# A change to a kernel

A Trainium2 kernel in Tile. Each change is traced through the code before it is run; then its result is given, and at the end why.

## The inputs

From the reference program:

~~~python
D_MODEL = 1024
BATCH = 1
SEQ = 1024
DEPTH = 1
HEAD_DIM = 64
ATTN_HEADS = 8
ATTN_W = ATTN_HEADS * HEAD_DIM
CONV_W = 256
MEM_HEADS = 4
MEM_W = MEM_HEADS * HEAD_DIM
MIX_W = ATTN_W + CONV_W + MEM_W
N_MEM = 256
DILATED_PATTERNS = ((128, 1), (512, 4), (2048, 16))
ROPE_THETA = 500000.0
ROT_DIM = HEAD_DIM // 4
CONV_K = 31
FFN_CONV_K = 3
D_FF = 2816
IN_COLS = 3 * ATTN_W + 2 * CONV_W + MEM_W
SPLITS = (ATTN_W, 2 * ATTN_W, 3 * ATTN_W, 3 * ATTN_W + 2 * CONV_W)
NORM_EPS = 1e-6
NEG_INF = -1e30
GRID_W = 64
CTX_LEN = 256
ROPE_THETA_2 = 10000.0
F32 = jnp.float32
A_HEADS = 4
A_QK = HEAD_DIM
A_V = 2 * HEAD_DIM
A_QBLOCK = 128
B_HEADS = 4
B_DK = HEAD_DIM // 2
B_DV = HEAD_DIM
B_GATE_RANK = 16
B_GATE_TAU = 16.0
B_CHUNK = 64
C_HEADS = 4
C_DH = HEAD_DIM
NA_ROWS = 8
NA_COLS = 16
A_WIDTH = A_HEADS * A_V
B_WIDTH = B_HEADS * B_DV
C_WIDTH = C_HEADS * C_DH
MIX_WIDTH = A_WIDTH + B_WIDTH + C_WIDTH
IN_WIDTH = sum(IN_SIZES)
N_GROUPS = 4
EXPERTS_PER_GROUP = 8
TOP_K = 2
def setup_inputs(seed=0):
    out = dict(first_inputs(seed))
    for name, value in second_inputs(seed + 1).items():
        if name != "x":
            out[name + "_2"] = value
    return out
def setup_inputs(seed=0):
    import zlib
    import numpy as np
    out = dict(_drawn_inputs(seed))
    spreads = {}
    factors = {'mix_norm_g': 5.757,
     'mem_norm_g': 8.0,
     'q_norm_g': 8.0,
     'k_norm_g': 8.0,
     'mq_norm_g': 8.0,
     'mk_norm_g': 8.0,
     'conv_dw_b': 4.134,
     'conv_ln_g': 5.199,
     'conv_ln_b': 6.263,
     'ffn_norm_g': 3.53,
     'ffn_dw_b': 3.458,
     'b_mod_2': 2.802,
     'norm1_g_2': 8.0,
     'norm2_g_2': 5.651,
     'diff_lambda_2': 4.728,
     'diff_sub_g_2': 43.133,
     'gla_w_decay_2': 3.892,
     'gla_b_decay_2': 8.0,
     'gla_norm_g_2': 8.0,
     'na_rel_bias_2': 64.0,
     'b_router_group_2': 8.0,
     'b_router_expert_2': 27.761,
     'final_g_2': 8.823}
    for name, (base, spread) in spreads.items():
        noise = np.random.default_rng([zlib.crc32(name.encode()), seed]).standard_normal(out[name].shape)
        drawn = base * np.exp(spread * noise) if base else spread * noise
        out[name] = jnp.asarray(drawn.astype(out[name].dtype))
    for name, factor in factors.items():
        out[name] = (out[name] * factor).astype(out[name].dtype)
    return out
~~~

## The kernel

This version passes the check below. Parts that the changes do not touch are left out, as marked.

~~~python
import math
from contextlib import ExitStack
import numpy as np
import concourse.bass as bass
import concourse.tile as tile
from concourse import mybir
from concourse.masks import make_identity
FT = mybir.dt.float32
FR = mybir.dt.float32r
BF = mybir.dt.bfloat16
I32 = mybir.dt.int32
AF = mybir.ActivationFunctionType
# ... lines 13 to 15 left out
P = 128
S = 1024
D = 1024
NT = S // P
# ... lines 20 to 97 left out
def build(tc, A, out, dbg=None, upto=99):
    nc = tc.nc
    H = mk_helpers(nc)
    L, R = "left", "right"
# ... lines 102 to 187 left out
    for t in range(NT):
# ... lines 189 to 193 left out
    proj(A["w_in"], 1024, 512, xh, xl, range(NT), v_c)
# ... lines 195 to 207 left out
    posi = c1p.tile([P, NT], I32, name="posi")
    with nc.allow_non_contiguous_dma(reason="positions by token tile"):
        nc.sync.dma_start(posi, A["positions"].rearrange("(t p) -> p t", p=P))
    posf = c1p.tile([P, NT], FT, name="posf")
    nc.vector.tensor_copy(posf, posi)
    cosT = c1p.tile([P, NT, 8], FT, name="cosT")
    sinT = c1p.tile([P, NT, 8], FT, name="sinT")
    ang = pre.tile([P, NT, 8], FT, name="ang", bufs=1)
# ... lines 216 to 221 left out
    for dst, off in ((sinT, 0.0), (cosT, 0.25)):
        nr = pre.tile([P, NT, 8], FT, name="nr", bufs=1)
        nc.vector.tensor_scalar(nr, ang, float(1 / (2 * math.pi)), off, OP.mult, OP.add)
        nc.vector.tensor_scalar(nr, nr, RND, RND, OP.add, OP.subtract)
        rr = pre.tile([P, NT, 8], FT, name="rr", bufs=1)
# ... lines 227 to 234 left out
    for n in ("q_norm_g", "k_norm_g"):
        rotC[n] = c1p.tile([P, NT, 2, 8], FT, name="rotC" + n[0])
        rotS[n] = c1p.tile([P, NT, 2, 8], FT, name="rotS" + n[0])
        sh = [P, NT, 8]
# ... lines 239 to 273 left out
    with nc.allow_non_contiguous_dma(reason="per-channel scalars"):
        for f in range(2):
            nc.sync.dma_start(cw[:, f], A["conv_dw_w"][:, f * P:(f + 1) * P].rearrange("k c -> c k"))
        for tl, nm in ((cb, "conv_dw_b"), (lng, "conv_ln_g"), (lnb, "conv_ln_b")):
            nc.sync.dma_start(tl, A[nm].rearrange("(f c) -> c f", c=P))
# ... lines 279 to 385 left out
    proj(A["w_in"], 512, 512, xh, xl, range(NT), k_c)
    proj(A["w_in"], 0, 512, xh, xl, range(NT), q_c)
    more_taps(31)
    proj(A["w_in"], 2048, 256, xh, xl, range(NT), qm_c)
# ... lines 390 to 632 left out
    hres = [resp.tile([P, D], FT, name=f"hres{t}") for t in reversed(range(NT))][::-1]
# ... lines 634 to 664 left out
    for n in range(2):
# ... lines 666 to 671 left out
        if n == 0:
            for t in range(NT):
# ... lines 674 to 683 left out
    for t in range(NT):
# ... lines 685 to 702 left out
    for t in range(NT):
# ... lines 704 to 711 left out
    for t in range(NT):
# ... lines 713 to 786 left out
    def ffn_down(parts, after=None):
        for t in range(NT):
# ... lines 789 to 860 left out
    if upto <= 3:
        for t in range(NT):
# ... lines 863 to 909 left out
    rC = qkap.tile([P, NT, 64], FT, name="rC")
    rS = qkap.tile([P, NT, 64], FT, name="rS")
# ... lines 912 to 1039 left out
    T2 = S + L2
# ... lines 1041 to 1044 left out
    scr_m2 = tc.dram_tile([NT, P, 4, P], FT, name="scr_m2")
# ... lines 1046 to 1052 left out
    kk = [[kap.tile([P, T2], FR, name=f"kk{h}{m}") for m in range(2)] for h in range(4)]
# ... lines 1054 to 1060 left out
    def linear():
# ... lines 1062 to 1073 left out
        bb = gl1.tile([P, 2, T2], FT, name="bb")
        with ExitStack() as p:
            gz = p.enter_context(tc.tile_pool(name="gz", bufs=1, side=R, reuse_waits="tile"))
            gT = gz.tile([32, T2], FT, name="gT")
            nc.sync.dma_start(gT, scr_g)
            seg = gz.tile([P, T2], FT, name="seg")
            nc.sync.dma_start(seg, A["c_seg"])
            za = gz.tile([P, 2, T2], FT, name="za")
# ... lines 1082 to 1095 left out
        for hp in range(2):
# ... lines 1097 to 1099 left out
            k2 = gl1.tile([P, T2], FT, name="k2")
# ... lines 1101 to 1118 left out
            ks = gl1.tile([P, T2], FT, name="ks")
# ... lines 1120 to 1234 left out
    def neighbourhood():
# ... lines 1236 to 1252 left out
        for hp in range(2):
            qn = n2.tile([P, S], FT, name="qn", bufs=1)
            kn = n2.tile([P, T2], FT, name="kn", bufs=1)
# ... lines 1256 to 1318 left out
    def keys():
        for h in range(4):
            raw = n2.tile([P, T2], FT, name="kraw", bufs=1)
# ... lines 1322 to 1340 left out
    d1 = pA.enter_context(tc.tile_pool(name="d1", bufs=1, side=R, reuse_waits="tile"))
# ... lines 1342 to 1347 left out
    S5 = aS.tile([P, 2, T2], FT, name="S5")
    O1 = aO.tile([P, 4, P], FT, name="O1")
    va = d1.tile([P, NTK, 512], FT, name="va")
# ... lines 1351 to 1354 left out
    gsB = d1.tile([P, P], FT, name="gsB")
# ... lines 1356 to 1358 left out
    l2 = d1.tile([P, 2], FT, name="l2")
# ... lines 1360 to 1363 left out
    nlam = d1.tile([P, 1], FT, name="nlam")
    nc.vector.tensor_tensor(nlam, l2[:, 1:2], l2[:, 0:1], OP.subtract)
    nc.vector.tensor_scalar(nlam, nlam, -LAM0, None, OP.add)
    ql = [d1.tile([P, 4, P], FR, name=f"ql{m}") for m in range(2)]
# ... lines 1368 to 1383 left out
    ent = w1p.tile([P, NT, 2, 2], I32, name="ent")
    rws = w1p.tile([P, NT, 2], I32, name="rws")
    nc.sync.dma_start(rws, A["c_rows"].rearrange("p (t k) -> p t k", k=2))
    nc.vector.tensor_copy(ent[:, :, :, 0], rws)
    run = w1p.tile([P, NT + 1, 32], BF, name="run")
# ... lines 1389 to 1411 left out
    lgs = w1p.tile([P, NT, 36], FT, name="lgs")
# ... lines 1413 to 1437 left out
        oh = w2p.tile([P, 2, n, 32], FT, name="oh", bufs=1)
        cd = w2p.tile([P, n, 32], FT, name="cd", bufs=1)
        for k, (v, m) in enumerate(((v1, mn1), (v2, mn2))):
            nc.vector.tensor_reduce(v, el, AX.X, OP.max)
            nc.vector.tensor_tensor(cd, el, wide(v, 32), OP.is_equal)
            yield
            nc.vector.scalar_tensor_tensor(cd, cd, -99.0, i32, OP.mult, OP.add)
            nc.vector.tensor_reduce(m, cd, AX.X, OP.min)
            yield
            nc.vector.tensor_tensor(oh[:, k], cd, wide(m, 32), OP.is_equal)
            if k == 0:
                nc.vector.scalar_tensor_tensor(el, oh[:, 0], -3e30, el, OP.mult, OP.add)
                yield
        nc.vector.tensor_tensor(dd, v2, v1, OP.subtract)
        nc.scalar.activation(dd, dd, AF.Exp)
        cc = w2p.tile([P, n, 32], BF, name="cc", bufs=1)
        nc.vector.tensor_tensor(cc, oh[:, 0], oh[:, 1], OP.add)
        yield
        for t in range(n):
            nc.vector.tensor_tensor(run[:, a + t + 1], run[:, a + t], cc[:, t], OP.add)
            if t % 3 == 2:
                yield
        nc.vector.tensor_scalar(w1, dd, 1.0, None, OP.add)
        nc.vector.reciprocal(w1, w1)
        yield
        pc = aT.tile([P, 512], FT, name="at")[:, :n * 32]
        nc.tensor.matmul(pc, tri[:, :P], cc, start=True, stop=False)
        nc.tensor.matmul(pc, tri[:, P:], run[:, a:b], start=False, stop=True)
        pv = pc.rearrange("p (n e) -> p n e", e=32)
        nc.vector.tensor_tensor(ent[:, a:b, 0, 1].bitcast(FT), w1, den, OP.mult)
        nc.vector.tensor_tensor(w1, w1, dd, OP.mult)
        nc.vector.tensor_tensor(ent[:, a:b, 1, 1].bitcast(FT), w1, den, OP.mult)
        yield
        sli = w2p.tile([P, 2, n], I32, name="sli", bufs=1)
        for k, m in enumerate((mn1, mn2)):
            nc.vector.tensor_tensor(oh[:, k], oh[:, k], pv, OP.mult)
            nc.vector.tensor_reduce(p_, oh[:, k], AX.X, OP.add)
            nc.vector.scalar_tensor_tensor(s_, m, float(CAP), p_, OP.mult, OP.add)
            nc.vector.tensor_scalar(sli[:, k], s_, float(99 * CAP), None, OP.add)
            yield
            for t in range(n):
                st = nc.gpsimd.indirect_dma_start(out=tbl, out_offset=bass.IndirectOffsetOnAxis(ap=sli[:, k, t:t + 1], axis=0),
                                                  in_=ent[:, a + t, k], in_offset=None)
                for o in scat:
                    tc.declare_no_dep(st.ins, o.ins, reason="the slots are unique")
                scat.append(st)
            yield
    class Tile128:
        def __init__(self, t):
            self.t = t
            self.ts = slice(t * P, t * P + P)
        def begin(self):
            t = self.t
            qh = d1.tile([P, 2, 4, P], FR, name="qh")
            qf = qh.bitcast(FT)
            for m in range(2):
                qr = d1.tile([P, 4, P], FT, name="qr")
                for b in range(2):
                    nc.sync.dma_start(qr[64 * b:64 * b + 64], scr_qa[:, 64 * m:64 * m + 64, self.ts].rearrange("h d n -> d h n"))
                nc.scalar.copy(qh[:, m], qr)
                a = slice(64 * m, 64 * m + 64)
                nc.vector.tensor_tensor(ql[m][a], qr[a], qf[a, m], OP.subtract)
            self.qh = qh
            mr = w2p.tile([P, 4, P], FT, name="mr", bufs=1)
            nc.sync.dma_start(mr, scr_m2[t])
            self.bh = w2p.tile([P, 4, P], FR, name="bmh")
            self.bl = w2p.tile([P, 4, P], FR, name="bml")
            nc.scalar.copy(self.bh, mr)
            nc.gpsimd.tensor_tensor(self.bl, mr, self.bh.bitcast(FT), OP.subtract)
            self.ob = d2.tile([P, 4, P], FT, name="ob")
            self.st = d2.tile([P, 4, 8], FT, name="ast")
        def scores(self, h):
            if h == 0:
                self.begin()
            st = self.st
            mx, dn = st[:, h, 0:2], st[:, h, 2:4]
            pp = []
            for m in range(2):
                for o, n in (((0, 512), (512, 512), (1024, 256)) if m == 0 else ((0, 256), (256, 512), (768, 512))):
                    nc.tensor.matmul(S5[:, m, o:o + n], self.qh[:, m, h], kk[h][m][:, o:o + n], start=True, stop=False)
# ... lines 1518 to 1524 stand in the diff
            nc.vector.reciprocal(rc, dn)
            nc.vector.scalar_tensor_tensor(cc, rc[:, 1:2], nlam, dn[:, 0:1], OP.mult, OP.mult)
            nc.vector.scalar_tensor_tensor(pp[0], pp[1], cc, pp[0], OP.mult, OP.add)
            self.pp = pp[0]
        def values(self, h):
            p = self.pp
            parts = []
            def turn(b0):
                nb_ = min(4, NTK - b0)
                pt = aT.tile([P, 512], FT, name="at")
                for b in range(nb_):
                    nc.tensor.transpose(pt[:, b * P:b * P + P], p[:, (b0 + b) * P:(b0 + b) * P + P], idn)
                dT = d2.tile([P, 4, P], FT, name="dT", bufs=4)
                evac(0 if b0 == 8 else 1, dT[:, :nb_], pt[:, :nb_ * P].rearrange("p (b n) -> p b n", n=P))
                parts.append((b0, nb_, dT))
            def mul(i):
                b0, nb_, dT = parts[i]
                for b in range(nb_):
                    nc.tensor.matmul(O1[:, h], dT[:, b], va[:, b0 + b, h * P:h * P + P], start=(b0 + b == 0), stop=(b0 + b == NTK - 1))
                if i == 2:
                    nc.vector.tensor_scalar(self.ob[:, h], O1[:, h], self.st[:, h, 4:5], None, OP.mult)
            return [lambda: turn(0), lambda: turn(4), lambda: mul(0), lambda: turn(8), lambda: mul(1), lambda: mul(2)]
        def subnorm(self):
            ob = self.ob
            sq = d2.tile([P, 4, P], FT, name="dT", bufs=4)
            nc.scalar.activation(sq, ob, AF.Square)
            ss = d2.tile([P, 4], FT, name="ass")
            nc.vector.tensor_reduce(ss, sq, AX.X, OP.add)
            rs = d2.tile([P, 4], FT, name="ars")
            H.rsqrt(d2, rs, ss, 4, 1.0 / P, EPS)
            for h in range(4):
                nc.vector.scalar_tensor_tensor(ob[:, h], ob[:, h], rs[:, h:h + 1], gsB, OP.mult, OP.mult)
        def project(self):
            t = self.t
            ah = w2p.tile([P, 4, P], FR, name="dmh", bufs=1)
            al_ = w2p.tile([P, 4, P], FR, name="dml", bufs=1)
            self.xr = w2p.tile([P, D], FT, name="xr", bufs=1)
            nc.sync.dma_start(self.xr, scr_x[self.ts, :])
            def turned():
                pt = aT.tile([P, 512], FT, name="at")
                for h in range(4):
                    nc.tensor.transpose(pt[:, h * P:h * P + P], self.ob[:, h], idn)
                hi_lo(pt.rearrange("p (h n) -> p h n", h=4), ah, al_)
            def half(n):
                ns = slice(n * 512, n * 512 + 512)
                ps = aT.tile([P, 512], FT, name="at")
                for i, k in enumerate((4, 5, 6, 7, 0, 1, 2, 3)):
                    hi, lo = (ah[:, k], al_[:, k]) if k < 4 else (self.bh[:, k - 4], self.bl[:, k - 4])
                    wh, wl = wo[k]
                    nc.tensor.matmul(ps, hi, wh[:, ns], start=(i == 0), stop=False)
                    nc.tensor.matmul(ps, hi, wl[:, ns], start=False, stop=False)
                    nc.tensor.matmul(ps, lo, wh[:, ns], start=False, stop=(i == 7))
                nc.vector.tensor_tensor(self.xr[:, ns], ps, self.xr[:, ns], OP.add)
            def norm():
                nc.sync.dma_start(scr_x2[self.ts, :], self.xr)
                h2 = w2p.tile([P, D], FT, name="h2", bufs=1)
                rs = row_rms(h2, w2p, self.xr, "w2s")
                nc.vector.scalar_tensor_tensor(h2, self.xr, rs, a2B, OP.mult, OP.mult)
                nc.gpsimd.tensor_tensor(h2, h2, m3B, OP.add)
                nc.sync.dma_start(scr_h2[self.ts, :], h2)
                self.h2 = h2
            def logits():
                hT = w2p.tile([P, KT, P], FT, name="hT", bufs=1)
                for hf in range(2):
                    pt = aT.tile([P, 512], FT, name="at")
                    for j in range(4):
                        nc.tensor.transpose(pt[:, j * P:j * P + P], self.h2[:, (4 * hf + j) * P:(4 * hf + j + 1) * P], idn)
                    evac(1, hT[:, 4 * hf:4 * hf + 4], pt.rearrange("p (k n) -> p k n", k=4))
                self.hT = hT
            def router():
                lgp = aT.tile([P, 512], FT, name="at")[:, :36]
                for k in range(KT):
                    nc.tensor.matmul(lgp, self.hT[:, k], wr[:, k], start=(k == 0), stop=(k == KT - 1))
                nc.vector.tensor_tensor(lgs[:, t], lgp, rb, OP.add)
# ... lines 1599 to 1605 stand in the diff
    for i, (tl, h) in enumerate(units):
        va_steps = tl.values(h)
        if tl.t > 0 and h == 0:
            proj_steps[tl.t - 1] = tiles[tl.t - 1].project()
# ... lines 1610 to 1619 stand in the diff
                extra.pop(0)()
            if routing:
                next(routing, None)
        for fn in extra:
            fn()
        if h == 3:
# ... lines 1626 to 1631 stand in the diff
        pass
    tb = w2p.tile([P, D], FT, name="xr", bufs=1)[:NE, :2 * P].bitcast(I32).rearrange("e (p w) -> e p w", w=2)
    nc.sync.dma_start(tb, tbl.rearrange("(e j p) w -> e j p w", e=NE, p=P)[:, 0])
    tf = d2.tile([P, 4, P], FT, name="dT", bufs=4)[:NE, :2]
    nc.vector.tensor_copy(tf[:, 0], tb[:, :, 0])
    nc.vector.tensor_copy(tf[:, 1], tb[:, :, 1].bitcast(FT))
    pt = aT.tile([P, 512], FT, name="at")
    for k in range(2):
        nc.tensor.transpose(pt[:, k * NE:k * NE + NE], tf[:, k], idn[:NE, :NE])
    nc.vector.tensor_copy(rowsT, pt[:, :NE])
    nc.vector.tensor_copy(gateT, pt[:, NE:2 * NE])
    nc.vector.tensor_scalar(toksT, rowsT, 1, None, OP.logical_shift_right)
    pc = aT.tile([P, 512], FT, name="at")[:, :32]
    nc.tensor.matmul(pc, tri[:, P:], run[:, NT], start=True, stop=True)
    o1 = w1p.tile([1, 4, 32], FT, name="o1")
    cnt, nbk, end, one = (o1[:, i] for i in range(4))
    nc.vector.tensor_copy(cnt, pc[0:1])
    nc.vector.memset(nbk, 0.0)
    nc.vector.memset(one, 1.0)
    for k in range(1, 8):
        nc.vector.scalar_tensor_tensor(nbk, cnt, 128.0 * k, nbk, OP.is_gt, OP.add)
    nc.vector.tensor_tensor_scan(end, one, nbk, 0.0, OP.mult, OP.add)
    o2 = w2p.tile([P, D], FT, name="h2", bufs=1)[0:1, :960].rearrange("p (w i e) -> p w i e", w=2, e=32)
    nc.sync.dma_start(o2[:, 0].rearrange("p i e -> p (i e)"), A["c_blki"])
    bv3 = [1, 15, 32]
    nc.vector.tensor_tensor(o2[:, 1], end.unsqueeze(1).broadcast_to(bv3), o2[:, 0], OP.is_le)
    o3 = w1p.tile([1, 4, 15], FT, name="o3")
    nc.vector.tensor_reduce(o3[:, 0], o2[:, 1], AX.X, OP.add)
    nc.vector.tensor_tensor(o2[:, 1], o2[:, 1], nbk.unsqueeze(1).broadcast_to(bv3), OP.mult)
    nc.vector.tensor_reduce(o3[:, 1], o2[:, 1], AX.X, OP.add)
    nc.vector.tensor_tensor(o3[:, 2], o2[:, 0, :, 0], o3[:, 1], OP.subtract)
    nc.vector.scalar_tensor_tensor(o3[:, 3], o3[:, 0], 8.0, o3[:, 2], OP.mult, OP.add)
    nc.vector.tensor_copy(ov[:, 0:1], end[:, 31:32])
    nc.vector.tensor_scalar(ov[:, 1:16], o3[:, 0], 31.0, None, OP.min)
    nc.vector.tensor_scalar(ov[:, 16:31], o3[:, 3], 1.0, 255.0, OP.add, OP.min)
    dump("gateT", gateT)
    pA.close()
    pK.close()
    if upto <= 6:
        es.close()
        return
    pE = ExitStack()
    erp = pE.enter_context(tc.tile_pool(name="erp", bufs=8, side=L, reuse_waits="tile"))
    ewp = pE.enter_context(tc.tile_pool(name="ewp", bufs=4, side=R, reuse_waits="tile"))
    e1p = pE.enter_context(tc.tile_pool(name="e1p", bufs=1, side=R, reuse_waits="tile"))
    e2p = pE.enter_context(tc.tile_pool(name="e2p", bufs=2, side=R, reuse_waits="tile"))
    eps_ = pE.enter_context(tc.tile_pool(name="eps_", bufs=2, space=PSUM, reuse_waits="tile"))
    ept = pE.enter_context(tc.tile_pool(name="ept", bufs=2, space=PSUM, reuse_waits="tile"))
    m5B = e1p.tile([P, D], FT, name="m5B")
    nc.sync.dma_start(m5B, bcast(scr_mod[5][0], D))
    WU, WD = A["w_expert_up_2"], A["w_expert_down_2"]
    def gather(idx):
        xe = e2p.tile([P, D], FT, name="xe")
        nc.gpsimd.memset(xe, 0.0)
        nc.gpsimd.indirect_dma_start(out=xe, out_offset=None, in_=scr_h2, in_offset=bass.IndirectOffsetOnAxis(ap=idx, axis=0),
                                     bounds_check=S - 1, oob_is_err=False)
        return xe
    def put(idx, ysb):
        nc.gpsimd.indirect_dma_start(out=scr_y, out_offset=bass.IndirectOffsetOnAxis(ap=idx, axis=0), in_=ysb, in_offset=None,
                                     bounds_check=2 * S - 1, oob_is_err=False)
    def transposed(src, nk, take):
        for b0 in range(0, nk, 4):
            pt = ept.tile([P, 512], FT, name="et")
            for j in range(4):
                nc.tensor.transpose(pt[:, j * P:j * P + P], src[:, (b0 + j) * P:(b0 + j + 1) * P], idn)
            take(b0, pt.rearrange("p (k n) -> p k n", k=4))
    nov = nc.values_load(ov[0:1, 0:1], min_val=0, max_val=15)
    with tc.For_i(0, nov) as i:
        ei = nc.sync.value_load(ov[0:1, bass.ds(i + 1, 1)], min_val=0, max_val=31)
        bi = nc.sync.value_load(ov[0:1, bass.ds(i + 16, 1)], min_val=0, max_val=255)
        ix = e2p.tile([P, 2], I32, name="ix")
        nc.sync.dma_start(ix, tbl.rearrange("(b p) w -> b p w", p=P)[bass.ds(bi, 1)].rearrange("o p w -> (o p) w"))
        tk = e2p.tile([P, 1], I32, name="tk")
        nc.vector.tensor_scalar(tk, ix[:, 0:1], 1, None, OP.logical_shift_right)
        xe = gather(tk)
        xT = e1p.tile([P, KT, P], FT, name="oxT")
        transposed(xe, KT, lambda b0, pv: nc.vector.tensor_copy(xT[:, b0:b0 + 4], pv))
        pg = [eps_.tile([P, 512], FT, name=f"eg{n}", bufs=2 if n < 2 else 1) for n in range(2)]
        for k in range(KT):
            w = e2p.tile([P, D], FT, name="ow")
# ... lines 1712 to 1719 left out
        py = [eps_.tile([P, 512], FT, name=f"ey{n}", bufs=1) for n in range(2)]
# ... lines 1721 to 1757 left out
        py = [eps_.tile([P, 512], FT, name=f"ey{n}", bufs=1) for n in range(2)]
# ... lines 1759 to 1773 left out
    for t in range(NT):
# ... lines 1775 to 1814 left out
~~~

## The check

Each version is built for the chip and then run in the instruction-level simulator with its race detector on. The run must end, and the outputs must be finite and agree with the reference within bounds. A version can fail by a data race, a semaphore race, a deadlock, NaN or inf, wrong values, a read of memory that it has not written, or a refusal by the build. The simulator fills memory that was never written with NaN and refuses most reads of bytes that still belong to an earlier tile. Tile gives a tile its slot at its first write; tiles of one tag take their slots in the order in which the code first writes them, while other ready work may be reordered; a deadlock over slots is found when the kernel is built. The race detector takes semaphore waits and drains, with what follows from them, as order. Queue order serves between TensorE's matmuls and transposes, except in the row-tile case below; on another engine it does not order a compute instruction's write after an earlier compute instruction's read, whatever the distance. It also counts as data races, when nothing orders them, two engines on one PSUM bank and 32-partition quadrant, reads included; two matmuls from different row tiles of one tiling mode into one bank and quadrant; and two Pool instructions in which different Q7 cores both read or both write the same 16 partitions, the cores being counted from each operand's start partition. A wait on an engine's compute instruction covers its earlier compute instructions. Most reads of SBUF or PSUM bytes last written under another tensor's name are refused, padding included.

## Change 1, to the kernel above

~~~diff
--- before.py
+++ after.py
@@ -1518,7 +1518,7 @@
                     nc.tensor.matmul(S5[:, m, o:o + n], ql[m][:, h], kk[h][m][:, o:o + n], start=False, stop=True)
                 nc.vector.tensor_reduce(mx[:, m:m + 1], S5[:, m], AX.X, OP.max)
                 nc.vector.tensor_scalar(mx[:, m:m + 1], mx[:, m:m + 1], -SC, None, OP.mult)
-                p = d1.tile([P, T2], FT, name="pp", bufs=3)
+                p = d1.tile([P, T2], FT, name=f"pp{m}", bufs=2 - m)
                 nc.scalar.activation(p, S5[:, m], AF.Exp, bias=mx[:, m:m + 1], scale=SC, accum_out=dn[:, m:m + 1])
                 pp.append(p)
             rc, cc = st[:, h, 4:6], st[:, h, 6:7]
@@ -1599,7 +1599,7 @@
             return [turned, lambda: half(0), lambda: half(1), norm, logits, router]
     tiles = [Tile128(t) for t in range(NT)]
     units = [(tl, h) for tl in tiles for h in range(4)]
-    WHEN = {0: ((1, 0),), 1: ((1, 1),), 2: ((1, 2), (1, 3)), 3: ((1, 4), (1, 5))}
+    WHEN = {0: ((1, 0), (2, 5)), 1: ((1, 1),), 2: ((1, 2), (1, 3)), 3: ((1, 4),)}
     proj_steps = {}
     routing = None
     tiles[0].scores(0)
@@ -1610,10 +1610,10 @@
         extra = [proj_steps[tl.t - d][j] for d, j in WHEN[h] if tl.t - d in proj_steps]
         if tl.t == NT - 1 and h == 0:
             routing = route(0, NT - 2)
-        va_steps[0]()
         if i + 1 < len(units):
             nt_, nh = units[i + 1]
             nt_.scores(nh)
+        va_steps[0]()
         for j, fn in enumerate(va_steps[1:]):
             fn()
             if j % 2 == 1 and extra:
@@ -1626,6 +1626,7 @@
             tl.subnorm()
     for _ in routing:
         pass
+    proj_steps[NT - 2][5]()
     for fn in tiles[-1].project():
         fn()
     for _ in route(NT - 2, NT):
~~~

### Trace

1. Hunks in order.
 - Hunk 1: `p` in `scores` leaves tag `pp` (3 slots) for `pp0` (2 slots, m=0) and `pp1` (1 slot, m=1), each FT [P, 1280].
 - Hunk 2: `WHEN` takes `router` (step 5) from distance 1 at h=3 to distance 2 at h=0. This touches `hT`, an `at` bank and `lgs[:, t]`.
 - Hunk 3: `va_steps[0]()` (turn(0), tags `at` and `dT`) now follows `nt_.scores(nh)`.
 - Hunk 4: `proj_steps[NT - 2][5]()` is added after the leftover routing and before the last `project()`.

2. Space in `d1`: three slots of 1280*4 = 5120 bytes before, and 2+1 slots of the same size after. There is no growth.

3. Do the new tags deadlock or overwrite a live `p`? Unit 0 takes pp0 slot 0 and pp1 slot 0. Its last read of pp1 is `scalar_tensor_tensor(pp[0], pp[1], cc, pp[0], ...)`, inside `scores` itself. Unit 1's scores then take pp0 slot 1 and pp1 slot 0, whose readers are already issued. Unit 2's scores need pp0 slot 0, whose readers are turn(0), turn(4) and turn(8) of unit 0. Those were all emitted in iteration 0, and unit 2's scores come in iteration 1. The last pair, units 30 and 31, alternates the same way. No wait points at later code.

4. Does the moved turn(0) read the wrong probabilities? Within one tile, scores(h+1) overwrites `self.pp`. However, `va_steps = tl.values(h)` runs first, and `p = self.pp` binds unit i's tile in the closure. `turn` therefore still sees the old pp0, which the second slot keeps alive.

5. PSUM: S5 is 2*1280*4 = 10240 bytes, five banks. `scores` uses neither `at` nor `dT`, so the relative order of those tags' first writes within an iteration does not change. The matmuls of `scores` move ahead of turn(0)'s transposes, in separate tiles. `start=True` clears bits over the bank it writes, as the Trainium skill's PSUM page says; S5 and the `at` tiles are separate live tiles, so no open group of one is cleared by the other.

6. `hT` (w2p, bufs=1) under the new `WHEN`. Logits of tile t-2 run at tile t-1, h=3; router of t-2 runs at tile t, h=0; logits of t-1 run at tile t, h=3. For t=1 the key -1 is absent, so the item is skipped. For t=2, router(0) runs at h=0, before logits(1) at h=3. For t=7, router(5) runs at h=0 and logits(6) at h=3. Router(6) is the added line, ahead of logits(7) in the last `project()`. One slot is enough, and each router reads its own `self.hT`.

7. Who reads `lgs`, and when? Router(t) is the printed writer of row t: `nc.vector.tensor_tensor(lgs[:, t], lgp, rb, OP.add)`. At tile 7, h=0, `routing = route(0, NT - 2)` covers rows 0 to 5. Before the change, router(5) ran at tile 6, h=3, a full unit earlier. Now it is the second entry of `extra` in the very iteration that starts routing.

8. That iteration by hand, i=28, tl.t=7, h=0: extra = [step 0 of tile 6, router(5)]. `va_steps[1:]` has five entries.
 - j=0: turn(4), no pop, next(routing) number 1.
 - j=1: mul(0), pop step 0 of tile 6, next number 2.
 - j=2: turn(8), next number 3.
 - j=3: mul(1), pop router(5), next number 4.

 `if routing:` stands in the loop body, outside the `j % 2` test, so three segments of `route` are emitted before row 5 is written.

9. Could those three segments avoid `lgs`? The head of `route` lies in lines 1413 to 1437, which are left out, and so do its first yields. The printed continuation already works on `el`, `v1`, `v2` and `den` over n=6 tiles, values that derive from the logits. The reading of `lgs` thus belongs at the head, over a:b = 0:6. An escape would need three yields before that read. No printed line fills `lgs` beforehand.

10. What does Tile do with it? It draws dependencies from program order. A read emitted before the write gets no wait on router(5), and the later write gets a WAR edge instead. The segments read row 5's 36 floats while they are unwritten: NaN if the bytes are fresh, or another tile's bytes if the space was used earlier.

11. The tail: router(6) is emitted after routing of 0:6 is drained and before `route(NT - 2, NT)`. Row 6 is therefore written before its reader, and row 7 comes from the last `project()`. These rows are in order.

12. Weighing: the tag split, the moved turn, `hT` and the tail all close. The forecast fault is `route(0, 6)` reading `lgs[:, 5]` before router(5) writes it, fixed by program order on every schedule. The check should meet it first as a read of unwritten or stale memory; NaN in the routing is the lesser alternative. The unseen head of `route` leaves a small doubt.

Verdict before the run: it reads memory that it has not written, or goes out of bounds (chance of passing: 5 in 100).

### Result

The version read memory that it had not written, or went out of bounds.

~~~text
RuntimeError: Attempt to read data for sbuf tensor lgs_15693 (id: 1842) accessed memory that's potentially conflicting with
  - gsq_15553 (line 1225, 
~~~

## Trying a fix

Steps 7, 8 and 10 found it: `lgs_15693` is the tile `route(0, NT - 2)` reads before router(5) writes row 5. Line 1225 belongs to `gsq_15553`, whose older bytes lie there; the message is cut. Routing must start after router(5), hence at h=1.

~~~diff
--- before.py
+++ after.py
@@ -1609,5 +1609,5 @@
             proj_steps[tl.t - 1] = tiles[tl.t - 1].project()
         extra = [proj_steps[tl.t - d][j] for d, j in WHEN[h] if tl.t - d in proj_steps]
-        if tl.t == NT - 1 and h == 0:
+        if tl.t == NT - 1 and h == 1:
             routing = route(0, NT - 2)
         if i + 1 < len(units):
~~~

Router(5) is popped at j=3 of tile 7, h=0, so rows 0 to 5 are written before the generator's first `next` at h=1. In-loop segments drop from 20 to 15; the drain takes any rest before router(6). No tile grows. The shifted `pc` overlaps other `at` tiles, but its readers need nothing from those later tiles. A hidden second fault remains the main risk. Chance of passing: 87 in 100.

The patched version passed the check.

The run confirms that starting `route` at h=1 closes the fault; the patched version was not run on a chip. That the early segments read row 5 rested on left-out lines, and the pass fits it. The patch cures the order and gives up only the interleaving of `route` with unit 28. Only the reading of row 5 has to follow router(5), so a start at h=1 is sufficient rather than required. The 20 and 15 count calls of `next`, since the number of segments in `route` rests on left-out lines. All four hunks stay, though none was tested alone. No other printed place needs mending.

## Why change 1 failed

The deciding rule is that Tile orders a read only after writes that stand earlier in the program. A read that stands before the write gets no wait on it, and the simulator refuses most reads of bytes that still belong to an earlier tile. In the kernel before the change, `(1, 5)` under h=3 wrote row 5 in unit 27. A chip would be harmed (not run): tile 5 would be routed from stale bytes, since the program order itself is wrong.

The trace in hindsight. The forecast was right, with the real cause. Steps 7 and 8 decided it, and they hold on a recount. Step 9 rested on left-out lines: it placed the read of `lgs` in the unseen head of `route`. Its last sentence holds for row 5 only, since routers 0 to 4 have written their rows by then. The failing run shows neither the row nor the segment that reads it, but it settles that bytes of `lgs` are read while they still belong to an earlier tile, and it decides step 10's open alternative for an earlier tile's bytes over NaN. The patched version keeps the tag split, the moved turn and the added tail line, and its pass agrees with steps 3 to 6 and 11.

To carry over. When a write is moved later in the program, check that every read that needs it still stands after it. Where the reader is a generator, count the `next` calls made before the write, and see whether the read lies in the segments that they run.
